# A change to a kernel

A Trainium2 kernel in Tile. Each change is traced through the code before it is run; then its result is given, and at the end why.

## The inputs

From the reference program:

~~~python
D_MODEL = 1024
BATCH = 1
SEQ = 256
DEPTH = 2
D_FF = 2816
NORM_EPS = 1e-6
LRU_WIDTH = 512
LRU_HEADS = 8
LRU_HEAD_DIM = LRU_WIDTH // LRU_HEADS
LRU_CONV_WIDTH = 4
LRU_C = 8.0
MLA_HEADS = 8
QK_NOPE_DIM = 64
QK_ROPE_DIM = 32
V_HEAD_DIM = 64
Q_LORA_RANK = 384
KV_LORA_RANK = 256
ROPE_THETA = 10000.0
Q_BLOCK = 128
CONV_CH = 512
CONV_WIDTH = 31
N_BRANCH = 3
IN_A = 2 * LRU_WIDTH
IN_B = Q_LORA_RANK + KV_LORA_RANK + QK_ROPE_DIM
IN_C = 2 * CONV_CH
IN_G = N_BRANCH * D_MODEL
D_IN = IN_A + IN_B + IN_C + IN_G
MAX_POS_OFFSET = 4096
kernel_name = 'hybrid_rglru_mla_conformer_macaron'
~~~

The reference program's inputs, by name, type and shape:

~~~text
x: float32 [1, 256, 1024]
positions: int32 [1, 256]
ffn1_norm: float32 [2, 1024]
ffn1_w1: float32 [2, 1024, 5632]
ffn1_w2: float32 [2, 2816, 1024]
mix_norm: float32 [2, 1024]
w_in: float32 [2, 1024, 5792]
b_in: float32 [2, 5792]
lru_conv_w: float32 [2, 4, 512]
lru_conv_b: float32 [2, 512]
lru_w_gate: float32 [2, 8, 64, 128]
lru_b_gate: float32 [2, 8, 128]
lru_lambda: float32 [2, 512]
lru_w_out: float32 [2, 512, 1024]
q_norm: float32 [2, 384]
w_uq: float32 [2, 384, 768]
kv_norm: float32 [2, 256]
w_ukv: float32 [2, 256, 1024]
mla_w_o: float32 [2, 512, 1024]
conv_dw_w: float32 [2, 31, 512]
conv_dw_b: float32 [2, 512]
conv_ln_g: float32 [2, 512]
conv_ln_b: float32 [2, 512]
conv_w_out: float32 [2, 512, 1024]
conv_b_out: float32 [2, 1024]
w_out: float32 [2, 1024, 1024]
ffn2_norm: float32 [2, 1024]
ffn2_w1: float32 [2, 1024, 5632]
ffn2_w2: float32 [2, 2816, 1024]
final_norm: float32 [1024]
~~~

## The kernel

This version passes the check below.

~~~python
import heapq
import math
from contextlib import ExitStack
import numpy as np
import concourse.bass as bass
import concourse.tile as tile
from concourse import mybir
from concourse._compat import with_exitstack
F32 = mybir.dt.float32
F32R = mybir.dt.float32r
I32 = mybir.dt.int32
AF = mybir.ActivationFunctionType
ALU = mybir.AluOpType
ADD, SUB, MUL = ALU.add, ALU.subtract, ALU.mult
P = 128
S = 256
D = 1024
DEPTH = 2
D_FF = 2816
KD = D // P
NM = D_FF // P
H = 8
NOPE, ROPE, VD = 64, 32, 64
QR, KVR = 384, 256
LW = 512
CC = 512
CW = 31
NB = 8
CHUNK = NB * P
EPS = 1e-6
BIG = 1e30
LATE = 4
LN_AT = 26, 31, 36
ATT_AT = 0, 2, 4, 7, 10, 13, 16, 19, 22, 25, 28
QK_SCALE = (NOPE + ROPE) ** -0.5
B_COLS = 2 * LW
C_COLS = B_COLS + QR + KVR + ROPE
G_COLS = C_COLS + 2 * CC
W_IN_ORDER = (
    ["kv0", "kv1", "q0", "q1", "q2", "kpe"]
    + [f"c{s}{i}" for i in range(4) for s in "21"]
    + [f"xa{i}" for i in range(4)]
    + [f"ge{i}" for i in range(4)]
)
def w_in_cols(name):
    if name == "kpe":
        x = B_COLS + QR + KVR + np.arange(ROPE)
        half = ROPE // 2
        return np.concatenate([x, x[half:], x[:half], np.full(64, -1)])
    kinds = {
        "kv": B_COLS + QR, "xa": 0, "ge": LW, "c1": C_COLS, "c2": C_COLS + CC,
        "ga": G_COLS, "gb": G_COLS + D, "gc": G_COLS + 2 * D, "q": B_COLS,
    }
    for k, base in kinds.items():
        if name.startswith(k) and name[len(k):].isdigit():
            return base + P * int(name[len(k):]) + np.arange(P)
    raise KeyError(name)
def uq_cols(h):
    c = h * (NOPE + ROPE)
    nope = c + np.arange(NOPE)
    pe = c + NOPE + np.arange(ROPE)
    swp = np.concatenate([pe[ROPE // 2:], pe[:ROPE // 2]])
    return np.concatenate([nope, pe, swp] if h % 2 == 0 else [pe, swp, nope])
def kn_cols(p):
    return np.concatenate([h * (NOPE + VD) + np.arange(NOPE) for h in (2 * p, 2 * p + 1)])
V_COLS = np.concatenate([h * (NOPE + VD) + NOPE + np.arange(VD) for h in range(H)])
def opening(n, l):
    return 3 if (n, l) == ("ffn1_", 0) else 1
def plan_layer(l):
    def ffn(n):
        first = opening(n, l)
        out = [(f"{n}w1", l, k, u * NM + m) for k in range(KD) for m in range(first) for u in range(2)]
        for m in range(first, NM):
            for u in range(2):
                out += [(f"{n}w1", l, k, u * NM + m) for k in range(KD)]
        for j in range(KD):
            out += [(f"{n}w2", l, k, j) for k in range(NM)]
        return out
    def tiles(names):
        return [("w_in", l, k, n) for n in names for k in range(KD)]
    def out_proj(name):
        return [(name, l, k, j) for j in range(KD) for k in range(4)]
    out = ffn("ffn1_")
    out += [("w_in", l, k, n) for k in range(KD) for n in W_IN_ORDER[:2]]
    out += tiles([n for n in W_IN_ORDER[2:] if n != "kpe"])
    out += [("kn", l, k, p) for p in range(4) for k in range(2)]
    out += [("v", l, k, c) for k in range(2) for c in range(4)]
    out += [("lru", l, g, c) for c in range(4) for g in range(2)]
    out += [("uq", l, k, h) for h in range(H) for k in range(3)]
    out += tiles([f"ga{j}" for j in range(KD)])
    out += out_proj("lru_w_out")
    out += tiles([f"gb{j}" for j in range(KD)])
    out += tiles([f"gc{j}" for j in range(KD)])
    out += out_proj("mla_w_o")
    out += out_proj("conv_w_out")
    out += [("w_out", l, k, j) for k in range(KD) for j in range(2)]
    out += [("w_out", l, k, j) for j in range(2, KD) for k in range(KD)]
    out += ffn("ffn2_")
    return out
PLAN = [b for l in range(DEPTH) for b in plan_layer(l)]
NCH = -(-len(PLAN) // NB)
def pack_weights(inp):
    out = np.zeros((NCH, P, NB, P), np.float32)
    picked = {}
    def cols(w, c):
        got = np.zeros((w.shape[0], len(c)), np.float32)
        got[:, c >= 0] = w[:, c[c >= 0]]
        return got
    for n, (kind, l, k, m) in enumerate(PLAN):
        rows = slice(k * P, (k + 1) * P)
        if kind == "lru":
            g = inp["lru_w_gate"][l]
            b = np.zeros((P, P), np.float32)
            for i in range(2):
                b[64 * i:64 * i + 64, 64 * i:64 * i + 64] = g[2 * m + i][:, 64 * k:64 * k + 64]
        elif kind in ("w_in", "kn", "v", "uq"):
            key = (kind, l, m)
            if key not in picked:
                if kind == "w_in":
                    picked[key] = cols(inp["w_in"][l], w_in_cols(m))
                elif kind == "kn":
                    picked[key] = cols(inp["w_ukv"][l], kn_cols(m))
                elif kind == "v":
                    picked[key] = cols(inp["w_ukv"][l], V_COLS[m * P:(m + 1) * P])
                else:
                    picked[key] = cols(inp["w_uq"][l], uq_cols(m))
            b = picked[key][rows]
        else:
            b = inp[kind][l][rows, m * P:(m + 1) * P]
        out[n // NB, :, n % NB, :] = b
    return out
def small_params():
    at, n = {}, 0
    def put(name, count):
        nonlocal n
        at[name] = (n, count)
        n += count
    for l in range(DEPTH):
        put(f"g1_{l}", 8)
    put("eps", 1)
    put("eps4", 1)
    put("mean", P)
    for l in range(DEPTH):
        put(f"gm_{l}", 8)
        put(f"g2_{l}", 8)
        put(f"b_in_{l}", 46)
        put(f"cw_{l}", 16)
        put(f"cb_{l}", 4)
        put(f"bg_{l}", 8)
        put(f"lam_{l}", 4)
        put(f"gq_{l}", 3)
        put(f"gkv_{l}", 2)
        put(f"dw_{l}", 4 * CW)
        put(f"db_{l}", 4)
        put(f"lg_{l}", 4)
        put(f"lb_{l}", 4)
        put(f"cob_{l}", 8)
    put("gf", 8)
    put("freq", 1)
    put("selc", 1)
    put("sels", 1)
    put("qea", 1)
    put("qeb", 1)
    put("qoa", 1)
    put("qob", 1)
    put("ident", P)
    put("mask", 3 * P)
    put("rep", P)
    put("ones", P)
    return at, n
PAR, NPAR = small_params()
HEAD = PAR["gm_0"][0]
IN_TILES = W_IN_ORDER + [f"{g}{j}" for g in ("ga", "gb", "gc") for j in range(KD)]
TILE_AT = {n: i for i, n in enumerate(IN_TILES)}
def pack_small(inp):
    out = np.zeros((P, NPAR), np.float32)
    def put(name, a):
        c, n = PAR[name]
        out[:, c:c + n] = a
    def tiled(v):
        return np.asarray(v).reshape(-1, P).T
    for l in range(DEPTH):
        put(f"g1_{l}", tiled(inp["ffn1_norm"][l]))
        put(f"gm_{l}", tiled(inp["mix_norm"][l]))
        put(f"g2_{l}", tiled(inp["ffn2_norm"][l]))
        b = np.zeros((P, len(IN_TILES)), np.float32)
        for i, n in enumerate(IN_TILES):
            c = w_in_cols(n)
            b[c >= 0, i] = inp["b_in"][l][c[c >= 0]]
        put(f"b_in_{l}", b)
        put(f"cw_{l}", np.asarray(inp["lru_conv_w"][l]).reshape(4, 4, P).transpose(2, 1, 0).reshape(P, 16))
        put(f"cb_{l}", tiled(inp["lru_conv_b"][l]))
        bg = np.asarray(inp["lru_b_gate"][l]).reshape(H, 2, 64)
        put(f"bg_{l}", np.concatenate([tiled(bg[:, i].reshape(-1)) for i in range(2)], 1))
        put(f"lam_{l}", tiled(inp["lru_lambda"][l]))
        put(f"gq_{l}", tiled(inp["q_norm"][l]))
        put(f"gkv_{l}", tiled(inp["kv_norm"][l]))
        put(f"dw_{l}", np.asarray(inp["conv_dw_w"][l]).reshape(CW, 4, P).transpose(2, 1, 0).reshape(P, 4 * CW))
        put(f"db_{l}", tiled(inp["conv_dw_b"][l]))
        put(f"lg_{l}", tiled(inp["conv_ln_g"][l]))
        put(f"lb_{l}", tiled(inp["conv_ln_b"][l]))
        put(f"cob_{l}", tiled(inp["conv_b_out"][l]))
    put("gf", tiled(inp["final_norm"]))
    inv = np.float32(10000.0) ** (-np.arange(0, ROPE, 2, dtype=np.float32) / np.float32(ROPE))
    p = np.arange(P)
    put("freq", inv[p % 16][:, None])
    quad, first = p // 32, p % 32 < 16
    put("selc", (quad % 2 == 0).astype(np.float32)[:, None])
    put("sels", np.where(quad % 2 == 1, np.where(first, -1.0, 1.0), 0.0).astype(np.float32)[:, None])
    put("qea", np.where(p >= 64, -QK_SCALE, 0.0).astype(np.float32)[:, None])
    put("qeb", np.where(p < 64, -QK_SCALE, 0.0).astype(np.float32)[:, None])
    put("qoa", np.where(p < 64, -QK_SCALE, 0.0).astype(np.float32)[:, None])
    put("qob", np.where(p >= 64, -QK_SCALE, 0.0).astype(np.float32)[:, None])
    put("eps", np.float32(EPS))
    put("ident", np.eye(P, dtype=np.float32))
    put("ones", np.float32(1.0))
    put("mean", np.float32(-4.0 / D))
    put("eps4", np.float32(4 * EPS))
    causal = np.where(np.arange(P)[None, :] <= p[:, None], 0.0, BIG).astype(np.float32)
    put("mask", np.concatenate([causal, np.zeros((P, P), np.float32), causal], 1))
    put("rep", (p[:, None] % 32 == p[None, :] % 32).astype(np.float32))
    return out
def pack_kpe(inp):
    c = w_in_cols("kpe")[0:64]
    return np.stack([w[:, c].reshape(KD, P, 64).transpose(1, 0, 2) for w in inp["w_in"]])
class View:
    def __init__(self, buf, shape, steps=(), parts=None, apart=None):
        self.buf, self.shape, self.steps = buf, shape, steps
        self.parts = range(buf.parts) if parts is None else parts
        self.apart = buf.parts > 1 if apart is None else apart
    def _then(self, shape, step, parts=None, apart=False):
        return View(self.buf, shape, self.steps + (step,), self.parts if parts is None else parts, apart)
    def __getitem__(self, idx):
        idx = idx if isinstance(idx, tuple) else (idx,)
        shape, parts = [], None
        for d, n in enumerate(self.shape):
            i = idx[d] if d < len(idx) else slice(None)
            picked = range(n)[i]
            if d == 1 and self.apart:
                parts = [self.parts[i]] if isinstance(i, int) else self.parts[i]
            if not isinstance(i, int):
                shape.append(len(picked))
        apart = self.apart and not any(isinstance(i, int) for i in idx[:2])
        return self._then(shape, lambda a: a[idx], parts, apart)
    def flat(self):
        p, a, b = self.shape
        return self._then([p, a * b], lambda x: x.rearrange("p a b -> p (a b)"))
    def spread(self, n):
        p, a = self.shape
        return self._then([p, n, a], lambda x: x.unsqueeze(1).to_broadcast([p, n, a]))
    def stretch(self, n):
        p, a = self.shape
        return self._then([p, a, n], lambda x: x.unsqueeze(2).to_broadcast([p, a, n]))
    def cut(self, n):
        p, a = self.shape
        return self._then([p, a // n, n], lambda x: x.rearrange("p (a n) -> p a n", n=n))
    def bitcast(self, dt):
        return self._then(self.shape, lambda x: x.bitcast(dt))
    def place(self):
        a = self.buf.place()
        for step in self.steps:
            a = step(a)
        return a
    @property
    def size(self):
        return math.prod(self.shape[1:])
class Buffer:
    def __init__(self, pool, shape, dt, tag, name, parts):
        self.pool, self.shape, self.dt, self.tag, self.name, self.parts = pool, shape, dt, tag, name, parts
        self.real, self.ops, self.slot = None, [], None
    def place(self):
        if self.real is None:
            self.real = self.pool.pool.tile(self.shape, self.dt, tag=self.tag, name=self.name, bufs=self.pool.bufs)
        return self.real
class Pool:
    def __init__(self, pool, bufs, psum=False):
        self.pool, self.bufs, self.psum = pool, bufs, psum
        self.buffers = {}
    def tile(self, shape, dt, tag=None, name=None, parts=1):
        b = Buffer(self, shape, dt, tag or name, name, parts)
        self.buffers.setdefault(b.tag, []).append(b)
        return View(b, shape)
class Op:
    def __init__(self, at, engine, dma, call, cost, table):
        self.at, self.engine, self.dma, self.call, self.cost, self.table = at, engine, dma, call, cost, table
        self.before, self.after, self.buffers = set(), set(), []
        self.due, self.start, self.end = 0.0, None, None
TABLES = {
    AF.Exp: 1, AF.Tanh: 1, AF.Silu: 2, AF.Gelu_apprx_tanh: 3, AF.Sqrt: 4, AF.Sin: 5, AF.Abs_reciprocal_sqrt: 6,
}
class Program:
    SIGNAL, LOAD, SWITCH, COLD = 0.13, 2.9, 1.28, 7.5
    def __init__(self, nc):
        self.nc, self.ops, self.last, self.reads = nc, [], {}, {}
        self.pools = []
    def pool(self, pool, bufs, psum=False):
        self.pools.append(Pool(pool, bufs, psum))
        return self.pools[-1]
    def engine(self, name):
        program = self
        class Recorder:
            def __getattr__(self, method):
                return lambda *a, **k: program.record(name, method, a, k)
        return Recorder()
    def cost(self, engine, method, args, kw, out, ins):
        n = out.size if isinstance(out, View) else ins[0].size
        sbuf = all(not v.buf.pool.psum for v in ins)
        column = lambda v: isinstance(v, View) and v.size == 1
        if method == "dma_start":
            return 0.45 if engine == "scalar" else max(0.45, n * 4 * P / 360e3)
        if engine == "tensor":
            if args[1].buf.dt == mybir.dt.bfloat16:
                return n / 2400
            t = n / 2400 + (0.0133 if n < 512 else 0.018) if args[1].buf.dt == F32R else n * 4 / 2400 + 0.005
            return t * 0.6 if args[1].shape[-1] == 64 else t
        if engine == "scalar":
            t = n / 1200 + (0.093 if sbuf else 0.06) + (0.09 if "accum_out" in kw else 0)
            return t + (0.1 if column(kw.get("scale")) else 0) + (0.06 if column(kw.get("bias")) else 0)
        if engine == "gpsimd":
            return 0.15 + n * 0.0018
        if method == "tensor_scalar" and sbuf and n > 16:
            return n / 1920 + 0.08
        t = (6 if method == "reciprocal" else 1) * n / 960 + 0.069
        return t + (0.06 if sbuf and any(map(column, ins)) else 0)
    def record(self, engine, method, args, kw):
        named, rest = dict(kw), list(args)
        outs = [named.pop("out") if "out" in kw else rest.pop(0)]
        if "accum_out" in kw:
            outs.append(named.pop("accum_out"))
        ins = [v for v in rest + list(named.values()) if isinstance(v, View)]
        real_outs = [v for v in outs if isinstance(v, View)]
        if method == "matmul" and not kw["start"]:
            ins = ins + real_outs
        def call():
            put = lambda v: v.place() if isinstance(v, View) else v
            getattr(getattr(self.nc, engine), method)(*map(put, args), **{k: put(v) for k, v in kw.items()})
        table = next((TABLES[a] for a in args if isinstance(a, AF) and a in TABLES), None)
        op = Op(len(self.ops), engine, method == "dma_start", call, self.cost(engine, method, args, kw, outs[0], ins), table)
        for views, writes in ((ins, False), (real_outs, True)):
            for v in views:
                if op not in v.buf.ops[-1:]:
                    v.buf.ops.append(op)
                    op.buffers.append(v.buf)
                for p in v.parts:
                    key = (id(v.buf), p)
                    if key in self.last:
                        op.before.add(self.last[key])
                    if writes:
                        op.before |= self.reads.get(key, set())
                        self.last[key], self.reads[key] = op, set()
                    else:
                        self.reads.setdefault(key, set()).add(op)
        op.before.discard(op)
        for o in op.before:
            o.after.add(op)
        self.ops.append(op)
    def lag(self, a, b):
        if a.engine == b.engine == "tensor":
            return 0.0
        return self.LOAD if a.dma else self.SIGNAL
    def set_due(self):
        later = {o: set(o.after) for o in self.ops}
        for pool in self.pools:
            for tiles in pool.buffers.values():
                slots = []
                for b in tiles:
                    first = b.ops[0]
                    if len(slots) < pool.bufs:
                        slots.append(b)
                        continue
                    done = [i for i, o in enumerate(slots) if o.ops[-1].at < first.at]
                    i = min(done, key=lambda i: slots[i].ops[-1].at)
                    for o in slots[i].ops:
                        later[o].add(first)
                    slots[i] = b
        t = 0.0
        for o in self.ops:
            if o.engine == "tensor":
                o.due = t
                t += o.cost
        earlier = {o: [] for o in self.ops}
        for o in self.ops:
            for a in later[o]:
                earlier[a].append(o)
        missing = {o: len(later[o]) for o in self.ops}
        limit = {o: t for o in self.ops}
        front = {}
        heap = [(-t, -o.at, o) for o in self.ops if not missing[o]]
        heapq.heapify(heap)
        while heap:
            _, _, o = heapq.heappop(heap)
            if o.engine != "tensor":
                o.due = min(limit[o], front.get(o.engine, t)) - o.cost
                front[o.engine] = o.due
            for b in earlier[o]:
                limit[b] = min(limit[b], o.due - self.lag(b, o))
                missing[b] -= 1
                if not missing[b]:
                    heapq.heappush(heap, (-limit[b], -b.at, b))
    def schedule(self):
        self.set_due()
        waits = {o: len(o.before) for o in self.ops}
        ready = {o: 0.0 for o in self.ops}
        open_ops = {}
        for o in self.ops:
            open_ops.setdefault(o.engine, [])
        tensor = [o for o in self.ops if o.engine == "tensor"]
        at = 0
        free = {e: 0.0 for e in open_ops}
        table = None
        slots = {(id(p), tag): [0.0] * p.bufs for p in self.pools for tag in p.buffers}
        unplaced = {(id(p), tag): list(b) for p in self.pools for tag, b in p.buffers.items()}
        left = {id(b): len(b.ops) for p in self.pools for t in p.buffers.values() for b in t}
        ends = {}
        def openable(o):
            if o.engine != "tensor":
                open_ops[o.engine].append(o)
        def room(o):
            t = 0.0
            for b in o.buffers:
                if b.slot is None:
                    key = (id(b.pool), b.tag)
                    have = slots[key]
                    if b not in unplaced[key][:len(have)]:
                        return None
                    t = max(t, min(have))
            return t
        for o in self.ops:
            if not waits[o]:
                openable(o)
        done = 0
        while done < len(self.ops):
            best = None
            for e, ops in open_ops.items():
                if e == "tensor":
                    ops = tensor[at:at + 1]
                    if not ops or waits[ops[0]]:
                        continue
                found = []
                for o in ops:
                    r = room(o)
                    if r is not None:
                        found.append((max(r, ready[o], free[e]), o))
                if not found:
                    continue
                t = min(f[0] for f in found)
                extra = lambda o: self.SWITCH if o.table and o.table != table else 0.0
                o = min((f[1] for f in found if f[0] <= t), key=lambda o: (o.due + 2 * extra(o), o.at))
                if best is None or t < best[0]:
                    best = (t, o, extra(o) if e == "scalar" else 0.0)
            t, o, extra = best
            if o.table:
                table = o.table
            o.start = t
            o.end = t + o.cost + extra
            if o.engine == "tensor" and t < self.COLD:
                o.end += o.cost
            free[o.engine] = o.end
            done += 1
            if o.engine == "tensor":
                at += 1
            else:
                open_ops[o.engine].remove(o)
            for b in o.buffers:
                key = (id(b.pool), b.tag)
                if b.slot is None:
                    b.slot = True
                    slots[key].remove(min(slots[key]))
                    unplaced[key].remove(b)
                ends[id(b)] = max(ends.get(id(b), 0.0), o.end + self.SIGNAL)
                left[id(b)] -= 1
                if not left[id(b)]:
                    slots[key].append(ends[id(b)])
            for a in o.after:
                ready[a] = max(ready[a], o.end + self.lag(o, a))
                waits[a] -= 1
                if not waits[a]:
                    openable(a)
    def issue(self):
        self.schedule()
        for o in sorted(self.ops, key=lambda o: (o.start, o.at)):
            o.call()
@with_exitstack
def mixer_kernel(ctx: ExitStack, tc: tile.TileContext, ws, wk, xt, par, pos, out):
    program = Program(tc.nc)
    V, A, G, T, sync = (program.engine(n) for n in ("vector", "scalar", "gpsimd", "tensor", "sync"))
    def pool(name, bufs, **kw):
        p = ctx.enter_context(tc.tile_pool(name=name, bufs=bufs, **kw))
        return program.pool(p, bufs, psum="space" in kw)
    cst, two = pool("cst", 1), pool("two", 2)
    raws, wsp = pool("raws", 7), pool("wsp", 5)
    xgp, big, tmp = pool("xgp", 16), pool("big", 22), pool("tmp", 8)
    mixp, attp, ptp = pool("mixp", 1), pool("attp", 3), pool("ptp", 2)
    psp = pool("psp", 8, space=bass.MemoryType.PSUM)
    def ps():
        return psp.tile([P, 512], F32, name="ps")
    halves = {}
    def bt(name="bt"):
        rest = halves.pop(name, None)
        if rest is None:
            both = big.tile([P, 2, S], F32, tag="pair", name=name, parts=2)
            rest, halves[name] = both[:, 0, :], both[:, 1, :]
        return rest
    def tt(name="tt"):
        return tmp.tile([P, S], F32, tag="tt", name=name)
    head = cst.tile([P, KD + 1, S], F32, name="xs", parts=KD + 1)
    xs = head[:, 1:, :]
    rest = cst.tile([P, NPAR - HEAD], F32, name="par")
    post = cst.tile([P, S], I32, name="post")
    warm = cst.tile([P, 1], F32, name="warm")
    def pc(name, i=0, n=1):
        c = PAR[name][0] + i
        return head[:, 0, c:c + n] if c < HEAD else rest[:, c - HEAD:c - HEAD + n]
    def whole(name):
        return pc(name, 0, PAR[name][1])
    class Weights:
        def __init__(self):
            self.at = 0
        def fetch(self, c):
            raw = raws.tile([P, NB, P], F32, name="raw", parts=NB)
            self.h, self.l = (wsp.tile([P, NB, P], F32R, name=n, parts=NB) for n in ("wh", "wl"))
            for a, b in ((0, 4), (4, NB)) if c == 0 else ((0, NB),):
                sync.dma_start(raw[:, a:b, :], ws[c][:, a:b, :])
            n = max(1, 4 >> c)
            for i in range(n):
                cut = slice(i * NB // n, (i + 1) * NB // n)
                A.activation(self.h[:, cut, :], raw[:, cut, :], AF.Copy)
                V.tensor_tensor(self.l[:, cut, :], raw[:, cut, :], self.h[:, cut, :].bitcast(F32), op=SUB)
        def block(self, kind, l, k, m, width=1):
            c, s = divmod(self.at, NB)
            assert PLAN[self.at] == (kind, l, k, m), (PLAN[self.at], (kind, l, k, m))
            if s == 0:
                self.fetch(c)
            self.at += width
            return self.h[:, s:s + width, :].flat(), self.l[:, s:s + width, :].flat()
    W = Weights()
    def gemm(acc, key, x, first, last):
        h, lo = W.block(*key)
        xh, xl = x[:, 0, :], x[:, 1, :]
        T.matmul(acc, h, xh, start=first, stop=False)
        T.matmul(acc, h, xl, start=False, stop=False)
        T.matmul(acc, lo, xh, start=False, stop=last)
    def gemm2(acc, key, x, first, last):
        h, lo = W.block(*key)
        if first:
            T.matmul(acc, h, x.flat(), start=True, stop=False)
        T.matmul(acc[:, 0:S], lo, x[:, 0, :], start=False, stop=False)
        if not first:
            T.matmul(acc, h, x.flat(), start=False, stop=last)
    def split(src, scale=None, name="sp", pool=None):
        pool = pool or big
        both = pool.tile([P, 2, S], F32R, tag="pair", name=name, parts=2)
        h, lo = both[:, 0, :], both[:, 1, :]
        if scale is None:
            A.activation(h, src, AF.Copy)
            V.tensor_tensor(lo, src, h.bitcast(F32), op=SUB)
        else:
            A.activation(h, src, AF.Copy, scale=scale)
            V.scalar_tensor_tensor(lo, src, scale, h.bitcast(F32), op0=MUL, op1=SUB)
        return both
    def rsqrt_of(sums, dim, keep):
        v, y, t = tt("rv"), tt("ry"), tt("rt")
        V.tensor_scalar(v, sums, 1.0 / dim, EPS, op0=MUL, op1=ADD)
        A.activation(y, sums, AF.Abs_reciprocal_sqrt, bias=pc("eps"), scale=1.0 / dim)
        V.scalar_tensor_tensor(t, v, -0.5, y, op0=MUL, op1=MUL)
        V.tensor_tensor(t, t, y, op=MUL)
        V.scalar_tensor_tensor(keep, t, 1.5, y, op0=ADD, op1=MUL)
        return keep
    def sum_rows(*src):
        acc = ps()
        for i, t in enumerate(src):
            T.matmul(acc[:, :S], whole("ones"), t, start=i == 0, stop=i == len(src) - 1)
        return acc[:, :S]
    class Norm:
        def __init__(self, gain):
            self.gain, self.x, self.n, self.final = gain, [], 0, gain == "gf"
            self.sq = two.tile([P, S], F32, name="sumsq")
            self.parts = [self.sq]
        def part(self, j):
            self.x.append(split(xs[:, j, :], pc(self.gain, j), "xg", xgp))
        def add(self, j):
            if not self.final:
                self.part(j)
            self.square(j)
        def square(self, j):
            if self.n == 0:
                A.activation(warm, xs[:, j, 0:1], AF.Abs_reciprocal_sqrt, bias=pc("eps"), scale=0.0)
                A.activation(self.sq, xs[:, j, :], AF.Square)
            else:
                s = tt("sq")
                A.activation(s, xs[:, j, :], AF.Square)
                if self.final and j == KD - 1:
                    self.parts.append(s)
                else:
                    V.tensor_tensor(self.sq, self.sq, s, op=ADD)
            self.n += 1
            if self.final:
                A.activation(xs[:, j, :], xs[:, j, :], AF.Copy, scale=pc(self.gain, j))
        def finish(self):
            self.r = two.tile([P, S], F32, name="r")
            acc = ps()[:, :S]
            for i, t in enumerate(self.parts):
                T.matmul(acc, whole("mean"), t, start=i == 0, stop=i == len(self.parts) - 1)
            y, t = tt("ry"), tt("rt")
            A.activation(y, acc, AF.Abs_reciprocal_sqrt, bias=pc("eps4"), scale=-1.0)
            V.scalar_tensor_tensor(t, acc, -4 * EPS, y, op0=ADD, op1=MUL)
            V.tensor_tensor(t, t, y, op=MUL)
            V.scalar_tensor_tensor(self.r, t, 3.0, y, op0=ADD, op1=MUL)
            self.next = []
        def apply(self, j):
            t = tt("xr")
            V.tensor_tensor(t, xs[:, j, :], self.r, op=MUL)
            self.next.append(split(t, pc(self.gain, j), "xg", xgp))
        def switch(self):
            self.x = self.next
    def ffn(n, l, norm, nxt, aside=None):
        hid = []
        def fold(pair, new=tt):
            got = []
            for acc, name in zip(pair, ("s", "u")):
                t = new(name)
                A.activation(t, acc[:, S:], AF.Copy)
                V.tensor_tensor(t, acc[:, 0:S], t, op=ADD)
                got.append(t)
            return got
        def gate(m, s, u):
            y = tt("hid")
            if m < late:
                V.tensor_tensor(s, s, norm.r, op=MUL)
            A.activation(s, s, AF.Silu)
            if m < late:
                V.tensor_tensor(s, s, norm.r, op=MUL)
            V.tensor_tensor(y, u, s, op=MUL)
            hid.append(split(y, name="hid"))
        first = opening(n, l)
        late = LATE + 2 * (first - 1)
        pairs = [[ps() for u in range(2)] for m in range(first)]
        for k in range(KD):
            for m in range(first):
                for u in range(2):
                    gemm2(pairs[m][u], (f"{n}w1", l, k, u * NM + m), norm.x[k], k == 0, k == KD - 1)
        waiting = [fold(p, bt if first > 1 else tt) for p in pairs]
        for m in range(first, NM):
            pair = [ps() for u in range(2)]
            for u in range(2):
                for k in range(KD):
                    gemm2(pair[u], (f"{n}w1", l, k, u * NM + m), norm.x[k], k == 0, k == KD - 1)
                    if (m, u, k) == (first, 0, 0):
                        norm.finish()
            if m == first:
                for i in range(first):
                    gate(i, *waiting[i])
            gate(m, *fold(pair))
            if m == first:
                for j in range(KD):
                    norm.apply(j)
            if m == late - 1:
                norm.switch()
            if m == late and aside:
                aside()
        for j in range(KD):
            if nxt.final and j == KD - 1:
                acc = ps()[:, :S]
                for k in range(NM):
                    gemm(acc, (f"{n}w2", l, k, j), hid[k], k == 0, k == NM - 1)
                V.scalar_tensor_tensor(xs[:, j, :], acc, 0.5, xs[:, j, :], op0=MUL, op1=ADD)
            else:
                acc = ps()
                for k in range(NM):
                    gemm2(acc, (f"{n}w2", l, k, j), hid[k], k == 0, k == NM - 1)
                for u in range(2):
                    V.scalar_tensor_tensor(xs[:, j, :], acc[:, u * S:u * S + S], 0.5, xs[:, j, :], op0=MUL, op1=ADD)
            nxt.add(j)
    def mixer(l, norm, nxt):
        def bias(t):
            return pc(f"b_in_{l}", TILE_AT[t])
        def hbias(t):
            return hb[l][:, TILE_AT[t]:TILE_AT[t] + 1]
        def mm(t):
            acc = ps()[:, :S]
            for k in range(KD):
                gemm(acc, ("w_in", l, k, t), norm.x[k], k == 0, k == KD - 1)
            return acc
        halves.clear()
        opened = W_IN_ORDER[:2]
        accs = [ps()[:, :S] for _ in opened]
        for k in range(KD):
            for t, acc in zip(opened, accs):
                gemm(acc, ("w_in", l, k, t), norm.x[k], k == 0, k == KD - 1)
        low = {}
        def take(t, acc):
            low[t] = bt(name="low")
            V.tensor_tensor(low[t], acc, norm.r, op=MUL)
            s = bt(name="lsq")
            A.activation(s, low[t], AF.Square, bias=bias(t))
            return s
        t = W_IN_ORDER[2]
        accs.append(ps()[:, :S])
        for k in range(KD):
            gemm(accs[-1], ("w_in", l, k, t), norm.x[k], k == 0, k == KD - 1)
            if k == 0:
                norm.finish()
        sq = {t: take(t, acc) for t, acc in zip(W_IN_ORDER, accs)}
        for j in range(KD):
            norm.apply(j)
        ssk, ssq = bt(name="ssk"), bt(name="ssq")
        V.tensor_tensor(ssk, sq["kv0"], sq["kv1"], op=ADD)
        for t in W_IN_ORDER[3:5]:
            sq[t] = take(t, mm(t))
        V.tensor_tensor(ssq, sq["q0"], sq["q1"], op=ADD)
        V.tensor_tensor(ssq, ssq, sq["q2"], op=ADD)
        kw = big.tile([P, 2, S], F32, tag="pair", name="kw").flat()
        sync.dma_start(kw.cut(64), wk[l])
        V.tensor_tensor(kw.cut(64), kw.cut(64), whole(f"gm_{l}").stretch(64), op=MUL)
        acc = ps()[:, :S]
        for k in range(KD):
            e = 64 * (k % 2)
            T.matmul(acc[e:e + 64], kw[:, 64 * k:64 * k + 64], xs[:, k, :], start=k < 2, stop=k >= KD - 2)
        kp = tt("kp")
        V.tensor_tensor(kp, acc, norm.r, op=MUL)
        kr = bt(name="kr")
        V.scalar_tensor_tensor(kr, kp, bias("kpe"), rot, op0=ADD, op1=MUL)
        norm.switch()
        cin = mixp.tile([P, 4, S], F32, name="cin", parts=4)
        conv = mixp.tile([P, 4, S], F32, name="conv", parts=4)
        def tap(i, k):
            n = CW - 1 - k
            w = half_taps[l][:, i * CW + k:i * CW + k + 1]
            if n == 0:
                A.activation(conv[:, i, :], cin[:, i, :], AF.Identity, scale=w, bias=pc(f"db_{l}", i))
            else:
                y = conv[:, i, n:]
                V.scalar_tensor_tensor(y, cin[:, i, 0:S - n], w, y, op0=MUL, op1=ADD)
        normed = {}
        for i in range(4):
            acc = mm(f"c2{i}")
            z = tt("c2")
            A.activation(z, acc, AF.Tanh, bias=hbias(f"c2{i}"), scale=0.5)
            if i == 1:
                rep = ps()[:, :S]
                T.matmul(rep, whole("rep"), kr, start=True, stop=True)
                for e, rows in ((0, slice(64, 128)), (1, slice(0, 64))):
                    A.activation(kt[e][rows], rep[rows].spread(4), AF.Copy)
                rk = rsqrt_of(sum_rows(ssk), KVR, bt(name="rk"))
                rq = rsqrt_of(sum_rows(ssq), QR, bt(name="rq"))
            acc = mm(f"c1{i}")
            y = tt("c1")
            A.activation(y, acc, AF.Identity, bias=bias(f"c1{i}"))
            V.scalar_tensor_tensor(cin[:, i, :], z, 1.0, y, op0=ADD, op1=MUL)
            for k in reversed(range(CW)):
                tap(i, k)
            if i in (2, 3):
                for t, r, g in (("kv", rk, "gkv"), ("q", rq, "gq")):
                    if (t == "kv") == (i == 2):
                        for c in range(2 if t == "kv" else 3):
                            y = tt("ln")
                            V.scalar_tensor_tensor(y, low[f"{t}{c}"], bias(f"{t}{c}"), r, op0=ADD, op1=MUL)
                            normed[f"{t}{c}"] = split(y, pc(f"{g}_{l}", c), "low")
        xin = mixp.tile([P, 4, S], F32, name="xin", parts=4)
        xa, xas = [], []
        for i in range(4):
            A.activation(xin[:, i, :], mm(f"xa{i}"), AF.Identity, bias=bias(f"xa{i}"))
            t = bt(name="xa")
            A.activation(t, xin[:, i, :], AF.Identity, scale=pc(f"cw_{l}", 4 * i + 3), bias=pc(f"cb_{l}", i))
            for n in range(1, 4):
                y = t[:, n:]
                V.scalar_tensor_tensor(y, xin[:, i, 0:S - n], pc(f"cw_{l}", 4 * i + 3 - n), y, op0=MUL, op1=ADD)
            xa.append(t)
        gel = []
        for i in range(4):
            t = bt(name="gel")
            A.activation(t, mm(f"ge{i}"), AF.Gelu_apprx_tanh, bias=bias(f"ge{i}"))
            gel.append(t)
            xas.append(split(xa[i], name="xas"))
        for p in range(4):
            acc = ps()[:, :S]
            for k in range(2):
                gemm(acc, ("kn", l, k, p), normed[f"kv{k}"], k == 0, k == 1)
            A.activation(kt[0][0:64, p, :], acc[0:64], AF.Copy)
            A.activation(kt[1][64:128, p, :], acc[64:128], AF.Copy)
        va = [ps(), ps()]
        for k in range(2):
            h, lo = W.block("v", l, k, 0, width=4)
            xh, xl = (normed[f"kv{k}"][:, i, :] for i in range(2))
            for t in range(2):
                c = slice(t * P, (t + 1) * P)
                T.matmul(va[t], xh[:, c], h, start=k == 0, stop=False)
                T.matmul(va[t], xh[:, c], lo, start=False, stop=False)
                T.matmul(va[t], xl[:, c], h, start=False, stop=k == 1)
        vt = mixp.tile([P, 2, 512], F32, name="vt", parts=2)
        for t in range(2):
            A.activation(vt[:, t, :], va[t], AF.Copy)
        us = {}
        for i in range(4):
            pr, pi = ps()[:, :S], ps()[:, :S]
            gemm(pr, ("lru", l, 0, i), xas[i], True, True)
            gemm(pi, ("lru", l, 1, i), xas[i], True, True)
            tr, ti, a, tw = tt("tr"), bt(name="ti"), bt(name="a"), bt(name="tw")
            A.activation(tr, pr, AF.Tanh, bias=hg[l][:, i:i + 1], scale=0.5)
            A.activation(ti, pi, AF.Tanh, bias=hg[l][:, 4 + i:5 + i], scale=0.5)
            c = 4 * l + i
            A.activation(a, tr, AF.Exp, bias=nsp[:, c:c + 1], scale=nsp[:, c:c + 1])
            A.activation(tw, tr, AF.Tanh, bias=sp4[:, c:c + 1], scale=sp4[:, c:c + 1])
            a2 = tt("a2")
            A.activation(a2, a, AF.Square)
            V.scalar_tensor_tensor(ti, ti, 1.0, xa[i], op0=ADD, op1=MUL)
            V.scalar_tensor_tensor(tw, a2, 1.0, tw, op0=ADD, op1=MUL)
            us[i] = (a, ti, tw)
        for i in range(4):
            a, ti, tw = us[i]
            A.activation(tw, tw, AF.Sqrt, scale=0.25)
        qt = []
        for h in range(H):
            acc = ps()[:, :S]
            for k in range(3):
                gemm(acc, ("uq", l, k, h), normed[f"q{k}"], k == 0, k == 2)
            t = bt(name="qt")
            V.tensor_tensor(t, acc, qrot[h % 2], op=MUL)
            qt.append(t)
        yas = []
        def recur(i):
            a, u, s = us.pop(i)
            V.tensor_tensor(u, u, s, op=MUL)
            hs = tt("hs")
            V.tensor_tensor_scan(hs, a, u, 0.0, op0=MUL, op1=ADD)
            V.tensor_tensor(gel[i], gel[i], hs, op=MUL)
            yas.append(split(gel[i], name="ya"))
        sm, pts, os_ = {}, {}, {}
        def scores(h):
            k = kt[h % 2][:, h // 2, :]
            acc = ps()
            T.matmul(acc[:, 0:P], qt[h][:, 0:P], k[:, 0:P], start=True, stop=True)
            T.matmul(acc[:, P:3 * P], qt[h][:, P:S], k, start=True, stop=True)
            s = attp.tile([P, 3 * P], F32, tag="s", name="s")
            st = attp.tile([P, 4], F32, tag="st", name="st")
            mask = whole("mask")
            for i, c in ((0, slice(0, P)), (1, slice(P, 3 * P))):
                V.tensor_tensor_reduce(out=s[:, c], in0=acc[:, c], in1=mask[:, c], scale=1.0, scalar=3e38,
                                       op0=ADD, op1=ALU.min, accum_out=st[:, i:i + 1])
            for i, c in ((0, slice(0, P)), (1, slice(P, 3 * P))):
                A.activation(s[:, c], s[:, c], AF.Exp, bias=st[:, i:i + 1], scale=-1.0, accum_out=st[:, 2 + i:3 + i])
            sm[h] = (s, st)
        def normalise(h):
            s, st = sm[h]
            V.reciprocal(st[:, 2:4], st[:, 2:4])
            A.activation(s[:, 0:P], s[:, 0:P], AF.Copy, scale=st[:, 2:3])
            A.activation(s[:, P:3 * P], s[:, P:3 * P], AF.Copy, scale=st[:, 3:4])
        def transposes(h):
            s, _ = sm.pop(h)
            acc = ps()
            for i in range(3):
                T.transpose(acc[:, i * P:(i + 1) * P], s[:, i * P:(i + 1) * P], whole("ident"))
            t = ptp.tile([P, 3 * P], F32, tag="pt", name="ptt")
            A.activation(t, acc[:, 0:3 * P], AF.Copy)
            pts[h] = t
        def values(p):
            o = ps()[:, :S]
            pair = [(64 * e, 2 * p + e, pts.pop(2 * p + e)) for e in range(2)]
            for c, h, t in pair:
                T.matmul(o[c:c + 64], vt[:, 0, h * VD:(h + 1) * VD], t[:, 0:S], start=True, stop=False)
            for c, h, t in pair:
                T.matmul(o[c:c + 64, P:S], vt[:, 1, h * VD:(h + 1) * VD], t[:, S:3 * P], start=False, stop=True)
            os_[p] = split(o, name="o")
        step = [0]
        def attend():
            s = step[0]
            step[0] += 1
            if s < H:
                scores(s)
            if s >= 4 and s % 2 == 0:
                values((s - 4) // 2)
            if 0 <= s - 2 < H:
                transposes(s - 2)
            if s < H:
                normalise(s)
        def slot(n):
            if n in ATT_AT:
                attend()
        gates = {}
        def gate(t):
            z = bt(name="gate")
            A.activation(z, mm(t), AF.Tanh, bias=hbias(t), scale=0.5)
            gates[t] = z
        for j in range(KD):
            slot(j)
            gate(f"ga{j}")
            if j < 4:
                recur(j)
        merged = {}
        for j in range(KD):
            slot(KD + j)
            acc = ps()[:, :S]
            for k in range(4):
                gemm(acc, ("lru_w_out", l, k, j), yas[k], k == 0, k == 3)
            y = bt(name="mg")
            V.scalar_tensor_tensor(y, gates.pop(f"ga{j}"), 1.0, acc, op0=ADD, op1=MUL)
            merged[j] = y
        for j in range(KD):
            slot(2 * KD + j)
            gate(f"gb{j}")
        def sum4(x):
            a, b = tt("a"), tt("b")
            V.tensor_tensor(a, x[:, 0, :], x[:, 1, :], op=ADD)
            V.tensor_tensor(b, x[:, 2, :], x[:, 3, :], op=ADD)
            V.tensor_tensor(a, a, b, op=ADD)
            return sum_rows(a)
        ycs, sums = [], {}
        def ln1():
            m = tt("mu")
            V.tensor_scalar(m, sum4(conv), 1.0 / CC, None, op0=MUL)
            V.tensor_tensor(conv, conv, m.spread(4), op=SUB)
            A.activation(cin, conv, AF.Square)
            sums["sq"] = cin
        def ln2():
            rl = rsqrt_of(sum4(sums["sq"]), CC, bt(name="rl"))
            V.tensor_tensor(conv, conv, rl.spread(4), op=MUL)
        def ln3(i):
            z = tt("z")
            A.activation(z, conv[:, i, :], AF.Silu, bias=pc(f"lb_{l}", i), scale=pc(f"lg_{l}", i))
            ycs.append(split(z, name="yc"))
        def late(n):
            slot(n)
            if n == LN_AT[0]:
                ln1()
            if n == LN_AT[1]:
                ln2()
            if n == LN_AT[2]:
                for i in range(4):
                    ln3(i)
        for j in range(KD):
            late(3 * KD + j)
            gate(f"gc{j}")
        while step[0] < H + 3:
            attend()
        for j in range(KD):
            late(4 * KD + j)
            acc = ps()[:, :S]
            for k in range(4):
                gemm(acc, ("mla_w_o", l, k, j), os_[k], k == 0, k == 3)
            y = tt("mb")
            V.scalar_tensor_tensor(y, gates.pop(f"gb{j}"), 1.0, acc, op0=ADD, op1=MUL)
            V.tensor_tensor(merged[j], merged[j], y, op=ADD)
        ms = []
        for j in range(KD):
            acc = ps()[:, :S]
            for k in range(4):
                gemm(acc, ("conv_w_out", l, k, j), ycs[k], k == 0, k == 3)
            y = tt("mc")
            A.activation(y, acc, AF.Identity, bias=pc(f"cob_{l}", j))
            V.scalar_tensor_tensor(y, gates.pop(f"gc{j}"), 1.0, y, op0=ADD, op1=MUL)
            V.tensor_tensor(merged[j], merged[j], y, op=ADD)
            ms.append(split(merged[j], 0.5, "mg"))
        pair = [ps() for _ in range(2)]
        for k in range(KD):
            for j in range(2):
                gemm2(pair[j], ("w_out", l, k, j), ms[k], k == 0, k == KD - 1)
        for j in range(KD):
            if j < 2:
                acc = pair[j]
            else:
                acc = ps()
                for k in range(KD):
                    gemm2(acc, ("w_out", l, k, j), ms[k], k == 0, k == KD - 1)
            for u in range(2):
                V.tensor_tensor(xs[:, j, :], xs[:, j, :], acc[:, u * S:u * S + S], op=ADD)
            nxt.add(j)
    hb, hg, half_taps = [], [], []
    rot = sp4 = nsp = qrot = kt = None
    def constants():
        nonlocal rot, sp4, nsp, qrot, kt
        for l in range(DEPTH):
            t = cst.tile([P, 46], F32, name=f"hb{l}")
            V.tensor_scalar(t, whole(f"b_in_{l}"), 0.5, None, op0=MUL)
            hb.append(t)
            t = cst.tile([P, 8], F32, name=f"hg{l}")
            V.tensor_scalar(t, whole(f"bg_{l}"), 0.5, None, op0=MUL)
            hg.append(t)
            t = cst.tile([P, 4 * CW], F32, name=f"taps{l}")
            V.tensor_scalar(t, whole(f"dw_{l}"), 0.5, None, op0=MUL)
            half_taps.append(t)
        lam, z, q, sp, acc = (cst.tile([P, 8], F32, name=f"lam{i}") for i in range(5))
        for l in range(DEPTH):
            V.tensor_copy(lam[:, 4 * l:4 * l + 4], whole(f"lam_{l}"))
        V.tensor_scalar(q, lam, -1.0, None, op0=MUL)
        V.tensor_scalar(sp, q, 0.0, None, op0=ALU.max)
        V.tensor_tensor(q, q, lam, op=ALU.min)
        A.activation(z, q, AF.Exp)
        V.tensor_scalar(q, z, 2.0, None, op0=ADD)
        V.reciprocal(q, q)
        V.tensor_tensor(z, z, q, op=MUL)
        V.tensor_tensor(q, z, z, op=MUL)
        V.tensor_scalar(acc, q, 1.0 / 17, 1.0 / 15, op0=MUL, op1=ADD)
        for n in (13, 11, 9, 7, 5, 3, 1):
            V.tensor_tensor(acc, acc, q, op=MUL)
            V.tensor_scalar(acc, acc, 1.0 / n, None, op0=ADD)
        V.tensor_tensor(acc, acc, z, op=MUL)
        V.scalar_tensor_tensor(sp, acc, 2.0, sp, op0=MUL, op1=ADD)
        sp4, nsp = cst.tile([P, 8], F32, name="sp4"), cst.tile([P, 8], F32, name="nsp")
        V.tensor_scalar(sp4, sp, 4.0, None, op0=MUL)
        V.tensor_scalar(nsp, sp, -4.0, None, op0=MUL)
        rot = cst.tile([P, S], F32, name="rot")
        qrot = [cst.tile([P, S], F32, name=f"qrot{i}") for i in range(2)]
        ang, n, c = tt("ang"), tt("n"), tt("c")
        V.tensor_copy(ang, post)
        V.tensor_scalar(ang, ang, pc("freq"), None, op0=MUL)
        V.tensor_scalar(n, ang, 1.0 / (2 * math.pi), 12582912.0, op0=MUL, op1=ADD)
        V.tensor_scalar(n, n, 12582912.0, None, op0=SUB)
        c1 = 6.28125
        c2 = float(np.float32(np.round((2 * math.pi - c1) * 2 ** 20) / 2 ** 20))
        c3 = float(np.float32(2 * math.pi - c1 - c2))
        for k in (c1, c2, c3):
            V.scalar_tensor_tensor(ang, n, -k, ang, op0=MUL, op1=ADD)
        V.tensor_scalar(ang, ang, 3.1415925, -3.1415925, op0=ALU.min, op1=ALU.max)
        V.tensor_scalar(c, ang, -1.0, None, op0=MUL)
        V.tensor_tensor(c, c, ang, op=ALU.min)
        V.tensor_scalar(c, c, math.pi / 2, None, op0=ADD)
        A.activation(c, c, AF.Sin)
        A.activation(ang, ang, AF.Sin)
        V.tensor_scalar(c, c, pc("selc"), None, op0=MUL)
        V.scalar_tensor_tensor(rot, ang, pc("sels"), c, op0=MUL, op1=ADD)
        V.tensor_scalar(qrot[0], rot, pc("qea"), pc("qeb"), op0=MUL, op1=ADD)
        V.tensor_scalar(qrot[1], rot, pc("qoa"), pc("qob"), op0=MUL, op1=ADD)
        kt = [cst.tile([P, 4, S], F32, name=f"kt{i}", parts=4) for i in range(2)]
    dummy = tmp.tile([P, S], mybir.dt.bfloat16, tag="tt", name="dummy")
    V.memset(dummy, 0.0)
    idle = ps()
    for _ in range(22):
        T.matmul(idle[:, :S], dummy[:, 0:P], dummy, start=True, stop=True)
    A.dma_start(head[:, 0:2, :], xt[:, 0:2, :])
    A.dma_start(head[:, 2:4, :], xt[:, 2:4, :])
    for j in range(4, KD + 1, 2):
        n = min(j + 2, KD + 1)
        sync.dma_start(head[:, j:n, :], xt[:, j:n, :])
    sync.dma_start(rest, par)
    sync.dma_start(post, pos)
    norm = Norm("g1_0")
    for j in range(KD):
        norm.add(j)
    for l in range(DEPTH):
        mix, second = Norm(f"gm_{l}"), Norm(f"g2_{l}")
        ffn("ffn1_", l, norm, mix, constants if l == 0 else None)
        mixer(l, mix, second)
        norm = Norm(f"g1_{l + 1}" if l + 1 < DEPTH else "gf")
        ffn("ffn2_", l, second, norm)
    norm.finish()
    for j, tag in ((0, "conv"), (4, "vt")):
        y = mixp.tile([P, 4, S], F32, tag=tag, name="y", parts=4)
        for i in range(0, 4, 2):
            V.tensor_tensor(y[:, i:i + 2, :], xs[:, j + i:j + i + 2, :], norm.r.spread(2), op=MUL)
            sync.dma_start(out[:, j + i:j + i + 2, :], y[:, i:i + 2, :])
    with tc.manual_schedule():
        program.issue()
def kernel(**inputs):
    import concourse.bacc as bacc
    from concourse.bass_utils import run_bass_kernel_spmd
    inp = {k: np.asarray(v) for k, v in inputs.items()}
    x = inp["x"].reshape(S, D)
    small = pack_small(inp)
    xt = np.zeros((P, KD + 1, S), np.float32)
    xt[:, 0, :HEAD] = small[:, :HEAD]
    xt[:, 1:] = x.T.reshape(KD, P, S).transpose(1, 0, 2)
    arrays = {
        "ws": pack_weights(inp),
        "wk": pack_kpe(inp),
        "xt": xt,
        "par": np.ascontiguousarray(small[:, HEAD:]),
        "pos": np.ascontiguousarray(np.broadcast_to(inp["positions"].reshape(1, S), (P, S))),
    }
    nc = bacc.Bacc("TRN2", target_bir_lowering=False, num_devices=1)
    args = [
        nc.dram_tensor(n, a.shape, mybir.dt.from_np(a.dtype), kind="ExternalInput").ap()
        for n, a in arrays.items()
    ]
    out = nc.dram_tensor("out", (P, KD, S), F32, kind="ExternalOutput").ap()
    with tile.TileContext(nc) as tc:
        mixer_kernel(tc, *args, out)
    r = run_bass_kernel_spmd(nc, [arrays], core_ids=[0])
    got = np.asarray(r.results[0]["out"])
    return np.ascontiguousarray(got.transpose(2, 1, 0).reshape(1, S, D))
~~~

## The check

Each version is built for the chip and then run in the instruction-level simulator with its race detector on. The run must end, and the outputs must be finite and agree with the reference within bounds. A version can fail by a data race, a semaphore race, a deadlock, NaN or inf, wrong values, a read of memory that it has not written, or a refusal by the build. The simulator fills memory that was never written with NaN and refuses most reads of bytes that still belong to an earlier tile. Tile gives a tile its slot at its first write; tiles of one tag take their slots in the order in which the code first writes them, while other ready work may be reordered; a deadlock over slots is found when the kernel is built.

## Change 1, to the kernel above

~~~diff
--- before.py
+++ after.py
@@ -312,7 +312,7 @@
             if args[1].buf.dt == mybir.dt.bfloat16:
                 return n / 2400
             t = n / 2400 + (0.0133 if n < 512 else 0.018) if args[1].buf.dt == F32R else n * 4 / 2400 + 0.005
-            return t * 0.6 if args[1].shape[-1] == 64 else t
+            return t * 0.6 if 64 in (args[1].shape[0], args[1].shape[-1]) else t
         if engine == "scalar":
             t = n / 1200 + (0.093 if sbuf else 0.06) + (0.09 if "accum_out" in kw else 0)
             return t + (0.1 if column(kw.get("scale")) else 0) + (0.06 if column(kw.get("bias")) else 0)
@@ -849,7 +849,10 @@
             s, _ = sm.pop(h)
             acc = ps()
             for i in range(3):
-                T.transpose(acc[:, i * P:(i + 1) * P], s[:, i * P:(i + 1) * P], whole("ident"))
+                for r in (0, 64):
+                    q = slice(r, r + 64)
+                    T.matmul(acc[:, i * P + r:i * P + r + 64], s[q, i * P:(i + 1) * P], whole("ident")[q, q],
+                             start=True, stop=True)
             t = ptp.tile([P, 3 * P], F32, tag="pt", name="ptt")
             A.activation(t, acc[:, 0:3 * P], AF.Copy)
             pts[h] = t
~~~

### Trace

1. The diff, hunk by hunk.
- Hunk 1, `Program.cost`: the factor 0.6 now also applies to TensorE ops whose `args[1].shape[0]` is 64. It touches `due`, `start`, `end` and the issue order only.
- Hunk 2, `transposes(h)`: each `T.transpose` becomes two `T.matmul`, r = 0 and 64. Output `acc[:, i*P+r : i*P+r+64]` (pool `psp`, tag `ps`, [128, 512] fp32, one bank), stationary `s[q, i*P:(i+1)*P]` (pool `attp`, tag `s`), moving `whole("ident")[q, q]` (tile `par`).

2. Hunk 1. `args[1]` is the stationary view. Only the new matmuls have `shape[0]` = 64; the kpe and `values` matmuls have 128 rows and last dim 64, already covered. New cost: 64·4/2400 + 0.005 = 0.112, times 0.6 = 0.067. TensorE order stays program order through `ops = tensor[at:at + 1]`. Edges `op.before` do not depend on cost, and `room` still gates slots. Other engines may shift a little within those edges; no value changes.

3. Hunk 2, arithmetic. A matmul computes lhsT.T @ rhs. lhsT = s[r:r+64, iP:iP+128] is [64, 128]; rhs = ident[r:r+64, r:r+64] is the 64×64 identity. Output [128, 64]: out[m, n] = s[r+n, iP+m], stored at column iP+r+n. The old transpose put s[c, iP+m] at acc[m, iP+c]. With c = r+n the two agree.

4. The loop by hand, h = 0:
- i=0, r=0: partitions 0–63 in, columns 0–63 out, bytes 0–255.
- i=0, r=64: partitions 64–127 in, columns 64–127, bytes 256–511.
- i=1, r=0: columns 128–191; r=64: columns 192–255.
- i=2, r=64 (last): columns 320–383, bytes 1280–1535.
All 384 columns read by `A.activation(t, acc[:, 0:3 * P], AF.Copy)` are written once, on 128 partitions, inside the 2048 bytes of one bank. The read is fully covered.

5. Accumulation flags. Every matmul has `start=True, stop=True`. Does a later start damage an earlier block? The Trainium skill, "PSUM — Partial Sum Buffer", states that a first matmul clears the written-bits over the bank, not the data. Each group is one matmul and none accumulates afterwards, so the six blocks keep their values.

6. Writers before the reads. `s` is written by `tensor_tensor_reduce`, the Exp and the two scaled copies of `normalise(h)`, at attend step h; `transposes(h)` runs at step h+2. `ident` arrives with `sync.dma_start(rest, par)`. Both views keep their buffer, with one part, so `record` adds the same edges as before. `whole("ident")[q, q]` gives shape [64, 64]. These reads are ordered and initialised.

7. Operand legality. Both operands are fp32 in SBUF, the output fp32 in PSUM. The Trainium skill, "TensorE: Matmul & The Clock Gate", states that the row tile position follows the partition where lhsT and rhs start, at 0/32/64/96, and the column position follows the output's start. For r=0: tile (0, 0). For r=64: both operands start at 64, tile (64, 0). Each is a legal position with K=64, M=128, N=64. A refusal by the build does not follow from these operands.

8. Neighbours on TensorE. The r=0 and r=64 matmuls are back to back, sit in different row tiles, and both write partitions 0–127 of the same bank, so they share all four quadrants. Can they be in flight together? The tensor page says matmuls in distinct row groups run concurrently, starting about 4 ns apart; program order of start and end does not prevent overlap. The Trainium skill, "PSUM — Partial Sum Buffer", warns that different row tiles cannot access one bank at the same time, that software has to synchronise them, and that such writes into one bank × quadrant raise the collision error from 4 fp32 columns up. Here each writes 64 columns. Disjoint columns do not help, since the unit is bank × quadrant.

9. Is there a wait between them? `lag` returns 0.0 for tensor to tensor, and the kernel places no semaphore of its own. Tile gives two TensorE instructions queue order only, which does not suffice across row tiles. All six matmuls write the single tile `acc = ps()`. Nothing separates them: five adjacent cross-row pairs per head, 8 heads, 2 layers.

10. Contrast with the existing halves. The kpe matmuls `acc[e:e + 64]` and `o[c:c + 64]` in `values` are column tiles: K=128, disjoint output quadrants. The new pair splits rows and shares output partitions, a different case.

11. Weighing. Values, coverage, flags and slots hold; hunk 1 only moves timing. The row-tile pair in one bank is present on every schedule, first at layer 0, `transposes(0)`, columns 0–63 against 64–127. The forecast is a PSUM bank conflict reported as a data race; a build-time refusal of the same pair is the lesser alternative.

Verdict before the run: it fails with a data race (chance of passing: 12 in 100).

### Result

The version failed with a data race.

~~~text
PsumBankConflict: PSUM bank conflict (core 0): PE WRITE(ps_3512) and the earlier PE WRITE(ps_3512) both use PSUM bank 1, partitions 0-31, and nothing orders them: the earlier instruction is PE instruction #1852 and engine PE is only synchronized with PE instructions through #1801. PSUM collision: two Tensor Engine matmuls from different row tiles (stationary operands at SBUF partitions 0 and 64, tiling mode 64x128) write the same PSUM bank quadrant (partitions 0-127 and 0-127) without ordering. The PE array runs different row tiles of one tiling mode concurrently; on trn2 this is NRT error 1004 (PSUM_COLLISION) at 4 or more fp32 columns per matmul and silently wrong sums at 1-2 columns.
Prior Instruction I-3513 :  PE Matmult wait:S[Activation_49]>=324 out=[dt.float32@ps_3512_set:[[512, 128], [1, 64]]] in=[dt.float32@par_429_set+501:[[1269, 64], [1, 64]], dt.float32@s_3345_set:[[384, 64], [1, 128]]] start_tensor_calc=True stop_tensor_calc=True tile_size=(64, 128) tile_position=(0, 0) 
Current Instruction I-3514 :  PE Matmult out=[dt.float32@ps_3512_set+64:[[512, 128], [1, 64]]] in=[dt.float32@par_429_set+81781:[[1269, 64], [1, 64]], dt.float32@s_3345_set+24576:[[384, 64], [1, 128]]] start_tensor_calc=True stop_tensor_calc=True tile_size=(64, 128) tile_position=(64, 0) 
~~~

## Trying a fix

Steps 8 and 9 found it. I-3513 at `tile_position=(0, 0)` and I-3514 at (64, 0) are the r = 0 and r = 64 matmuls, both writing `ps_3512` in bank 1; PE is synchronized only through #1801, before #1852. Each row tile needs its own PSUM tile.

~~~diff
--- before.py
+++ after.py
@@ -848,12 +848,13 @@
         def transposes(h):
             s, _ = sm.pop(h)
-            acc = ps()
+            accs = {r: ps() for r in (0, 64)}
             for i in range(3):
-                for r in (0, 64):
+                for r, acc in accs.items():
                     q = slice(r, r + 64)
                     T.matmul(acc[:, i * P + r:i * P + r + 64], s[q, i * P:(i + 1) * P], whole("ident")[q, q],
                              start=True, stop=True)
             t = ptp.tile([P, 3 * P], F32, tag="pt", name="ptt")
-            A.activation(t, acc[:, 0:3 * P], AF.Copy)
+            for r, acc in accs.items():
+                A.activation(t.cut(P)[:, :, r:r + 64], acc[:, 0:3 * P].cut(P)[:, :, r:r + 64], AF.Copy)
             pts[h] = t
         def values(p):
~~~

Every bank now sees one row tile, and its reuse waits for the ScalarE copy that read it. Each copy moves three written runs of 64 columns; together they fill all 384 columns of `t`. The main new risk is slots: two of eight `ps` tiles per head, but no accumulation group is open in `attend`, so earlier tiles can drain. The strided three-dimensional views follow forms already used by `cut` and slicing. Chance of passing: 88 in 100.

The patched version passed the check.

The patched version passed, so the shared bank is gone in the simulator; it was not run on a chip. The patch cures the fault: both row tiles keep their place in the issue order and no wait is added between them. It takes a second PSUM tile per head and splits one ScalarE copy into two. The cost factor of hunk 1 stays, and no run tested it alone.

## Why change 1 failed

The rule comes from the Trainium skill, "PSUM — Partial Sum Buffer": different row tiles may not write one bank × quadrant at once, and software must order them. Before the change each `T.transpose` used all 128 rows, so there was no second row tile. On a chip the same page gives error 1004 from 4 fp32 columns per matmul, and these write 64 (not run on a chip).

The trace in hindsight. Step 8 decided it, and step 9 confirmed that no wait separates the pair. The result settles step 11's alternative: the build accepted the pair and the simulator's race detector reported it. The message bears out the tile positions of step 7 and the columns of step 11; it does not name the layer or head, so `transposes(0)` of layer 0 is likely. The patched version passed with one PSUM tile per row tile, which agrees with steps 3 to 6: the arithmetic, coverage and ordering of the inputs held.

To carry over. When a matmul or transpose is split along the contraction partitions, so that operands start at different SBUF partitions such as 0 and 64, check whether the pieces write the same PSUM bank and quadrant; disjoint columns do not separate them, while one PSUM tile per row tile does, and so does a wait for the earlier row tile's completion. The same holds for any two TensorE writes from different row tiles of one tiling mode, whether or not they were once one matmul.
